# A change to a kernel

A Trainium2 kernel in raw Bass. Each change is traced through the code before it is run; then its result is given, and at the end why.

## The inputs

From the reference program:

~~~python
D_MODEL = 1024
BATCH = 1
SEQ = 256
DEPTH = 2
DEC_BATCH = 8
DEC_SEQ = 16
PAST_LEN = 128
CHUNK = 64
H_A = 4
DH_A = 64
H_B = 4
DK_B = 64
DV_B = 128
GATE_RANK = 16
GATE_TAU = 16.0
GLA_BLOCK = 64
H_C = 4
DH_C = 64
H_IDX = 4
D_IDX = 64
TOPK_MAX = 256
D_FF = 2816
SB_BLOCK = 128
DSA_BLOCK = 64
MACARON_W = 0.5
EPS = 1e-6
MIX_WIDTH = H_A * DH_A + H_B * DV_B + H_C * DH_C
IN_COLS = (H_A * DH_A, H_A * DH_A, H_A * DH_A,
           H_B * DK_B, H_B * DK_B, H_B * DV_B, H_B * DV_B, GATE_RANK,
           H_C * DH_C, DH_C, DH_C, H_IDX * D_IDX, D_IDX, H_IDX)
D_IN = sum(IN_COLS)
SPLIT_POINTS = tuple(int(v) for v in np.cumsum(IN_COLS)[:-1])
kernel_name = 'hybrid_stream_encoder_step'
_drawn_inputs = setup_inputs
def setup_inputs(seed: int = 0) -> dict:
    key = jax.random.key(seed)
    ks = jax.random.split(key, 24)
    nrm = lambda k, shape, s: jax.random.normal(k, shape, jnp.float32) * s
    return {
        'x_prompt': nrm(ks[0], (BATCH, SEQ, D_MODEL), 1.0),
        'x_sample': nrm(ks[1], (DEC_BATCH, DEC_SEQ, D_MODEL), 1.0),
        'cache_k_sb': nrm(ks[2], (DEPTH, DEC_BATCH, PAST_LEN, H_A, DH_A), 1.0),
        'cache_v_sb': nrm(ks[3], (DEPTH, DEC_BATCH, PAST_LEN, H_A, DH_A), 1.0),
        'cache_k_dsa': nrm(ks[4], (DEPTH, DEC_BATCH, PAST_LEN, DH_C), 1.0),
        'cache_v_dsa': nrm(ks[5], (DEPTH, DEC_BATCH, PAST_LEN, DH_C), 1.0),
        'cache_k_idx': nrm(ks[6], (DEPTH, DEC_BATCH, PAST_LEN, D_IDX), 1.0),
        'state_gla': nrm(ks[7], (DEPTH, DEC_BATCH, H_B, DK_B, DV_B), 0.5),
        'c_prompt': nrm(ks[8], (BATCH, D_MODEL), 1.0),
        'c_sample': nrm(ks[9], (DEC_BATCH, D_MODEL), 1.0),
        'w_ada': nrm(ks[10], (DEPTH, D_MODEL, 9 * D_MODEL), 0.5 * D_MODEL ** -0.5),
        'b_ada': nrm(ks[11], (DEPTH, 9 * D_MODEL), 0.01),
        'norm_gains': 1.0 + nrm(ks[12], (DEPTH, 6, D_MODEL), 0.05),
        'w_ffn1_in': nrm(ks[13], (DEPTH, D_MODEL, 2 * D_FF), D_MODEL ** -0.5),
        'w_ffn1_out': nrm(ks[14], (DEPTH, D_FF, D_MODEL), D_FF ** -0.5),
        'w_ffn2_in': nrm(ks[15], (DEPTH, D_MODEL, 2 * D_FF), D_MODEL ** -0.5),
        'w_ffn2_out': nrm(ks[16], (DEPTH, D_FF, D_MODEL), D_FF ** -0.5),
        'w_in': nrm(ks[17], (DEPTH, D_MODEL, D_IN), D_MODEL ** -0.5),
        'w_gla_gate': nrm(ks[18], (DEPTH, GATE_RANK, H_B * DK_B), GATE_RANK ** -0.5),
        'b_gla_gate': nrm(ks[19], (DEPTH, H_B * DK_B), 0.1),
        'gla_norm': 1.0 + nrm(ks[20], (DEPTH, H_B * DV_B), 0.05),
        'w_out': nrm(ks[21], (DEPTH, MIX_WIDTH, D_MODEL), MIX_WIDTH ** -0.5),
    }
def setup_inputs(seed=0):
    import zlib
    import numpy as np
    out = dict(_drawn_inputs(seed))
    spreads = {}
    factors = {}
    for name, (base, spread) in spreads.items():
        noise = np.random.default_rng([zlib.crc32(name.encode()), seed]).standard_normal(out[name].shape)
        drawn = base * np.exp(spread * noise) if base else spread * noise
        out[name] = __import__('jax').numpy.asarray(drawn.astype(out[name].dtype))
    for name, factor in factors.items():
        out[name] = (out[name] * factor).astype(out[name].dtype)
    return out
~~~

## The kernel

This version passes the check below. Parts that the changes do not touch are left out, as marked.

~~~python
from contextlib import ExitStack
import concourse.bass as bass
from concourse import mybir
ALU = mybir.AluOpType
ACT = mybir.ActivationFunctionType
F32 = mybir.dt.float32
F32R = mybir.dt.float32r
AX = mybir.AxisListType.X
P = 128
EPS = 1e-6
MACARON_W = 0.5
GATE_TAU = 16.0
# ... lines 13 to 18 left out
        self.sem = ctx.enter_context(nc.semaphore(name))
        self.per_layer, self.step, self.start, self.before = per_layer, step, start, before
    def credit(self, engine):
        engine.sem_inc(self.sem, self.start)
    def at(self, layer, n):
        return layer * (self.per_layer * self.step) + (n * self.step + (self.start + self.before * self.step))
def encoder_program(nc, T):
    x_prompt, x_sample = T["x_prompt"], T["x_sample"]
    _, SEQ, D = x_prompt.shape
    B, S, _ = x_sample.shape
    DEPTH, _, PAST, HA, DH = T["cache_k_sb"].shape
# ... lines 30 to 37 left out
    NP, NS = SEQ, B * S
    N = NP + NS
    TT = N // P
    KD = D // P
# ... lines 42 to 45 left out
    NK = PAST + 2 * S
    PAIRS = B // 2
# ... lines 48 to 52 left out
    NU = 24
# ... lines 54 to 60 left out
    U_WIN = U_F1OUT + KF // 2
    U_WOUT = U_WIN + NU // 2
# ... lines 63 to 93 left out
        earlier = [k for k in range(m) if ada_order[k] == ada_order[m]]
# ... lines 95 to 97 left out
    with ExitStack() as ctx:
# ... lines 99 to 110 left out
        act_hi = place("act_hi", [P, KD, N], F32R)
        act_lo = place("act_lo", [P, KD, N], F32R)
# ... lines 113 to 126 left out
        ident = place("ident", [P, P])
# ... lines 128 to 185 left out
        own_tok = [spare_tok[:], gate_tok[:, 0, :], gate_tok[:, 1, :]]
# ... lines 187 to 230 left out
        sb_swT = put("sb_swT", [P, PAIRS, P])
        gstate_new = put("gstate_new", [P, B, 2, DV])
        put = overlay(tile_at(VA))
        keep_s = put("keep_s", [P, PAIRS, NK])
# ... lines 235 to 251 left out
        ps = ctx.enter_context(nc.psum_tensor("ps", [P, 8, 512], F32))
        def sig(name, per_layer, step=1, start=0, before=0):
            return Signal(ctx, nc, name, per_layer, step, start, before)
        sem = lambda name: ctx.enter_context(nc.semaphore(name))
# ... lines 256 to 292 left out
        sample_tr = sig("sample_tr", 3, before=1)
        prompt_tr = sig("prompt_tr", 3 * 4, before=4)
        y_ready = sig("y_ready", 3 * KD)
        act_ready = sig("act_ready", 3 * KD)
# ... lines 297 to 299 left out
        gate_read = sig("gate_read", 6)
# ... lines 301 to 329 left out
        keep_ready = sig("keep_ready", 5)
# ... lines 331 to 339 left out
        wt_tr = sig("wt_tr", 5)
        wt_ready = sig("wt_ready", 5)
        pv_mm = sig("pv_mm", 6)
        mix_hi = sig("mix_hi", 3)
        mix_lo = sig("mix_lo", 3)
# ... lines 345 to 373 left out
        def sample_view(rows, h, bank):
            return ps[rows, bank, :].rearrange("p (b c h t) -> p c h b t", c=2, h=2, t=S)[:, :, h, :, :]
        def gla_banks(h):
            c, e = h // 2, h % 2
# ... lines 378 to 383 stand in the diff
        KA_BANK = (2, 3, 0, 1)
        TM_BANK = (2, 3, 0, 2, 3, 0)
        def per_seq(component):
            return mod[:, component, :, 1:NSEQ].unsqueeze(3).broadcast_to([P, KD, B, S])
# ... lines 388 to 396 left out
        def prompt_chunk(f):
            return ps[:, PT_BANK[f // 2], (f % 2) * NP:(f % 2) * NP + NP]
# ... lines 399 to 485 left out
        def _(pool):
# ... lines 487 to 531 left out
            for l in range(DEPTH):
# ... lines 533 to 586 left out
                pool.wait_ge(act_ready.sem, act_ready.at(l, 2 * KD))
# ... lines 588 to 608 left out
                pool.tensor_tensor(k_out, k_out, k, ALU.mult).then_inc(k_out_ready.sem, 1)
                pool.tensor_tensor(k_in[:], k_in[:], k, ALU.mult)
                pool.tensor_tensor(q_in, q_in, q, ALU.mult).then_inc(qk_ready.sem, 1)
# ... lines 612 to 644 left out
                for h in range(HB):
# ... lines 646 to 649 left out
                    pool.tensor_tensor(gla_out[:, h, :], gla_out[:, h, :], U[:, RB + h, :], ALU.mult).then_inc(gla_gated.sem, 1)
# ... lines 651 to 669 left out
        def _(act):
# ... lines 671 to 681 left out
            def ada(n, bank=ADA_BANK, rows=ada_rows):
                act.wait_ge(ada_used, n * 4 + 4)
                act.wait_ge(ada_tr, n)
                act.activation(rows[:], ps[:, bank, 0:256], ACT.Copy).then_inc(ada_rows_ready, 1)
            def ada_pair(n):
                act.wait_ge(ada_used, 4 * n + 8)
                act.wait_ge(ada_tr, n)
                act.activation(ada_rows[:], ps[:, ADA_BANK, 0:256], ACT.Copy).then_inc(ada_rows_ready, 1)
                act.activation(ada_rows_b[:], ps[:, ADA_BANK_B, 0:256], ACT.Copy).then_inc(ada_rows_ready, 1)
# ... lines 691 to 695 left out
            act.activation(first_hi[:], w_raw[0][:], ACT.Copy).then_inc(hi_ready.sem, 1)
            ada(1)
            for l in range(DEPTH):
                def split_hi(u, slot):
                    act.wait_ge(raw_landed[slot].sem, raw_landed[slot].at(l, 0) + (u // 2 + 1) * 32)
                    act.wait_ge(unit_used.sem, unit_used.at(l, 0) + (u - 1))
                    act.activation(w_hi[slot][:], w_raw[slot][:], ACT.Copy).then_inc(hi_ready.sem, 1)
                def split_first_hi(u, units_done):
                    act.wait_ge(raw_landed[u % 2].sem, raw_landed[u % 2].at(l, 0) + (u // 2 + 1) * 32)
                    act.wait_ge(unit_used.sem, unit_used.at(l, units_done))
                    act.activation(first_hi[:], w_raw[u % 2][:], ACT.Copy).then_inc(hi_ready.sem, 1)
                def split_hi_in_loop(j, u):
# ... lines 708 to 710 left out
                    act.activation(w_hi[slot][:], w_raw[slot][:], ACT.Copy).then_inc(hi_ready.sem, 1)
                def modulate(nth):
# ... lines 713 to 716 left out
                    for f in range(KD):
# ... lines 718 to 721 left out
                        act.activation(y[:, f, :], prompt_chunk(f), ACT.Identity, scale=scale, bias=shift).then_inc(y_ready.sem, 1)
# ... lines 723 to 780 left out
                def w_in_unit(n, meanwhile=None):
# ... lines 782 to 785 left out
                    act.activation(U[:, WIN_TILES[n], :], ps[:, win_bank(n), 0:N], ACT.Copy).then_inc(u_even.sem, 1)
# ... lines 787 to 794 left out
                def copy_kvi():
                    act.wait_ge(kvi_tr.sem, kvi_tr.at(l, 1))
                    act.activation(TM[:, 0:2, TM_KV:TM_W], ps[:, 4, :].rearrange("p (t n) -> p t n", n=256), ACT.Copy)
                    act.activation(TM[:, 2, TM_KV:TM_W], ps[:, 5, 0:256], ACT.Copy).then_inc(kvi_ready.sem, 1)
                    for n, dst in ((1, ki_dup), (0, kc_dup)):
                        act.wait_ge(dup_mm.sem, dup_mm.at(l, n + 1))
                        act.activation(dst[:], ps[:, 6 + n, 0:N], ACT.Copy).then_inc(dup_ready.sem, 1)
# ... lines 802 to 806 left out
                def copy_dsa_keys():
                    for g in range(4):
                        act.wait_ge(kt_tr.sem, kt_tr.at(l, g + 1))
                        act.activation((kcT, kiT)[g // 2][:, 4 * (g % 2):4 * (g % 2) + 4, :],
                                       ps[:, (6, 7, 4, 5)[g], :].rearrange("p (b k) -> p b k", k=P), ACT.Copy).then_inc(kt_ready.sem, 1)
# ... lines 812 to 828 left out
                def decays_and_dsa_weights():
# ... lines 830 to 837 left out
                    act.activation(dsa_swT[:, 0:2, :], ps[:, 4:6, N:N + P], ACT.Copy).then_inc(dsa_act_copied.sem, 1)
                def new_weights(bank, ready):
                    for i in range(PAIRS):
                        rows = slice(32 * i, 32 * i + 32)
                        ins = act.activation(snT[rows, i, :], ps[rows, bank, 0:P], ACT.Copy)
                    ins.then_inc(ready.sem, 1)
                def copy_new_and_values():
                    act.wait_ge(dsa_tr.sem, dsa_tr.at(l, HA + 1))
# ... lines 846 to 864 left out
                def mix_prompts(c):
                    act.wait_ge(pv_mm.sem, pv_mm.at(l, 3 + c + 1))
                    act.activation(act_hi[:, c, 0:NP], ps[:, SB_PV_BANK + c, 0:NP], ACT.Copy).then_inc(mix_hi.sem, 1)
# ... lines 868 to 874 left out
                def copy_tm(n):
                    g, t = n // TT, n % TT
                    act.wait_ge(tm_tr.sem, tm_tr.at(l, n + 1))
                    act.activation(TM[:, t, 512 * g:512 * g + 512], ps[:, TM_BANK[n], :], ACT.Copy).then_inc(tm_copied.sem, 1)
# ... lines 879 to 894 left out
                act.activation(act_hi[:, 6:8, :], dsa_out[:], ACT.Copy).then_inc(dsa_hi.sem, 1)
                for h in range(HA):
                    act.wait_ge(z_mm.sem, z_mm.at(l, 5 + h + 1))
                    act.activation(keep[:, h, :], ps[:, 4 + h, 0:N], ACT.Sigmoid, scale=-QSCALE).then_inc(keep_ready.sem, 1)
# ... lines 899 to 901 left out
                act.activation(keep_s[:, 0:3, :], ps[:, 0, 0:3 * NK].rearrange("p (i k) -> p i k", k=NK), ACT.Sigmoid, scale=-QSCALE)
                act.activation(keep_s[:, 3, :], ps[:, 1, 0:NK], ACT.Sigmoid, scale=-QSCALE).then_inc(keep_ready.sem, 1)
                def copy_turned(h):
                    act.wait_ge(wt_tr.sem, wt_tr.at(l, h + 1))
                    act.activation(sb_wT[:, h, :], ps[:, SB_TURN_BANK[h], 0:N], ACT.Copy).then_inc(wt_ready.sem, 1)
                def square_and_scale(h):
                    act.wait_ge(gla_mm.sem, gla_mm.at(l, h + 1))
                    prompt, sample = gla_banks(h)
                    act.activation(gla_sqs[h][:, 0:NP], prompt, ACT.Square)
                    act.activation(gla_sqs[h][:, NP:N], sample, ACT.Square).then_inc(gla_sq.sem, 1)
                    gain = params_t[:, 120 + h:121 + h]
                    act.activation(gla_out[:, h, 0:NP], prompt, ACT.Identity, scale=gain)
                    act.activation(gla_out[:, h, NP:N], sample, ACT.Identity, scale=gain).then_inc(gla_copied.sem, 1)
# ... lines 915 to 920 left out
                square_and_scale(2)
                square_and_scale(3)
                mix_prompts(0)
                mix_prompts(1)
                act.wait_ge(wt_tr.sem, wt_tr.at(l, 5))
                act.activation(sb_swT[:], ps[:, 2, :].rearrange("p (i r) -> p i r", r=P), ACT.Copy)
                new_weights(3, wt_ready)
                for h in range(HB):
                    act.wait_ge(gla_mean_mm.sem, gla_mean_mm.at(l, h + 1))
                    act.activation(gla_stds[h], ps[:, 4 + h, 0:N], ACT.Sqrt, bias=eps_col).then_inc(gla_std.sem, 1)
                split_hi(U_WOUT + 1, (U_WOUT + 1) % 2)
                mix_samples()
                for h in range(HB):
                    act.wait_ge(gla_f32.sem, gla_f32.at(l, h + 1))
                    act.activation(act_hi[:, 2 + h, :], gla_out[:, h, :], ACT.Copy).then_inc(gla_hi.sem, 1)
                    if h == 1:
                        split_hi(U_WOUT + 2, (U_WOUT + 2) % 2)
                split_hi(U_WOUT + 3, (U_WOUT + 3) % 2)
                act.wait_ge(gla_lo.sem, gla_lo.at(l, HB))
                split_first_hi(U_F2IN, U_WOUT + 1)
# ... lines 941 to 959 left out
        def _(dve):
# ... lines 961 to 965 left out
            dve.tensor_copy(silu_cT[:], ps[:, 6, 0:KD * 32].rearrange("p (f n) -> p f n", n=32)).then_inc(cT_ready, 1)
# ... lines 967 to 969 left out
            def norm_x(k):
                dve.reciprocal(st(k, X_RSTD), st(k, X_STD))
                dve.drain()
                dve.tensor_scalar(own_tok[TILES[k]], x[:, TILES[k], :], st(k, X_RSTD), None, ALU.mult).then_inc(x_normed.sem, 1)
# ... lines 974 to 976 left out
            def ada(n, component, bias_at, bank=ADA_BANK_B):
# ... lines 978 to 980 left out
                for j in range(2):
                    ins = dve.tensor_tensor(dst[:, :, j, :],
                                            ps[:, bank, j * P:(j + 1) * P].rearrange("p (q s) -> p q s", q=4)[:, :, 0:NSEQ],
                                            bias[:, :, j].unsqueeze(2).broadcast_to([P, 4, NSEQ]), ALU.add)
                ins.then_inc(mod_ready, 1)
            def fold_gain(component, gain_at):
                norm, role = component // 3, component % 3
                m = mod[:, component, :, :]
                gain = params_t[:, gain_at:gain_at + KD].unsqueeze(2).broadcast_to([P, KD, NSEQ])
                if role == 1:
                    return dve.scalar_tensor_tensor(out=m, in0=m, scalar=1.0, in1=gain, op0=ALU.add, op1=ALU.mult)
                return dve.scalar_tensor_tensor(out=m, in0=m, scalar=1.0 if norm == 1 else MACARON_W, in1=gain,
                                                op0=ALU.mult, op1=ALU.mult)
            samples_4d = lambda t: t.rearrange("p (f b t) -> p f b t", f=KD, t=S)
            def scale_samples(nth):
                dve.wait_ge(sample_tr.sem, sample_tr.at(0, nth))
                dve.tensor_tensor(samples_4d(own_tok[2]), samples_4d(ps[:, 4:6, :].rearrange("p a n -> p (a n)")),
                                  per_seq(3 * (nth % 3) + 1), ALU.mult)
                dve.drain()
            def shift_samples(nth):
                dve.tensor_tensor(samples_4d(own_tok[2]), samples_4d(own_tok[2]), per_seq(3 * (nth % 3)), ALU.add)
# ... lines 1002 to 1008 left out
            dve.tensor_tensor(first_lo[:], w_raw[0][:], first_hi[:].bitcast(F32), ALU.subtract).then_inc(lo_ready.sem, 1)
            ada(1, 0, P)
            dve.drain()
            for l in range(DEPTH):
                def split_lo(g, slot):
                    dve.wait_ge(hi_ready.sem, hi_ready.at(l, 1) + g)
                    dve.tensor_tensor(w_lo[slot][:], w_raw[slot][:], w_hi[slot][:].bitcast(F32), ALU.subtract).then_inc(lo_ready.sem, 1)
                def split_first_lo(u):
                    dve.wait_ge(hi_ready.sem, hi_ready.at(l, u + 1))
                    dve.tensor_tensor(first_lo[:], w_raw[u % 2][:], first_hi[:].bitcast(F32), ALU.subtract).then_inc(lo_ready.sem, 1)
                def modulate_samples(nth):
                    if l > 0 or nth > 0:
                        scale_samples(3 * l + nth)
                    shift_samples(nth)
                def split_samples():
                    tok = own_tok[2].rearrange("p (f n) -> p f n", f=KD)
# ... lines 1025 to 1035 stand in the diff
                    wait_y(dve, l, nth, k)
                    dve.tensor_tensor(own_tok[tile][:, 512:1024], y_half(tile, 1), gate[:, 512:1024], ALU.mult).then_inc(y_right_gated.sem, 1)
                    dve.wait_ge(y_left_squared.sem, y_left_squared.at(l, TT * nth + k + 1))
                    dve.tensor_scalar(st(k, LEFT_MEAN), st(k, LEFT_SUM), EPS, None, ALU.add).then_inc(y_left_mean.sem, 1)
                    dve.tensor_tensor(own_tok[tile][:, 0:512], y_half(tile, 0), gate[:, 0:512], ALU.mult)
# ... lines 1041 to 1043 left out
                    dve.scalar_tensor_tensor(out=x[:, tile, :], in0=own_tok[tile], scalar=st(k, Y_RSTD), in1=x[:, tile, :],
                                             op0=ALU.mult, op1=ALU.add).then_inc(x_ready.sem, 1)
# ... lines 1046 to 1059 left out
                def spread_gate(nth):
                    dve.drain()
                    dve.tensor_copy(spare_tok[:].rearrange("p (f b t) -> p f b t", f=KD, t=S), per_seq(3 * nth + 2)).then_inc(gate_spread.sem, 1)
                def read_gate(nth, n):
                    dve.wait_ge(gate_tr.sem, gate_tr.at(l, 2 * nth + n + 1))
                    dve.tensor_copy(gate_tok[:, n, :], ps[:, 6:8, :].rearrange("p a n -> p (a n)")).then_inc(gate_read.sem, 1)
                    dve.drain()
                def hidden(u0, h0, j, s):
                    split_lo(j + (u0 + s + 1), (u0 + s + 1) % 2)
                    dve.wait_ge(silu_ready.sem, silu_ready.at(l, h0 + s + 1) + j)
                    dve.tensor_tensor(hid_f32[:], silu_g[:, s % 2, :], ps[:, IN_BANK[s % 2] + 1, 0:N], ALU.mult)
# ... lines 1071 to 1075 left out
                    dve.tensor_tensor(hid_lo[:, chunk, :], one, hid_hi[:, chunk, :].bitcast(F32), ALU.subtract).then_inc(hidden_ready.sem, 1)
# ... lines 1077 to 1082 left out
                gain_of = lambda component: 72 + KD * (component // 3 * 2 + (component % 3 == 2))
# ... lines 1084 to 1114 left out
                def proj_out(u0, units, nth):
                    with dve.Fori(0, (units - 3) // 2) as i:
                        for s in range(2):
                            split_lo(i * 2 + (u0 + s + 1), (u0 + s + 1) % 2)
                    spread_gate(nth)
                    read_gate(nth, 0)
# ... lines 1121 to 1129 stand in the diff
                    four_hidden(U_F1IN, 0, i * 4, lambda: ada(i + (n0 - 1), i + (component - 1), i * 8 + (8 * component - 8)))
                done = 4 * groups
# ... lines 1132 to 1144 left out
                modulate_samples(1)
                split_samples()
                split_prompts(1)
                def w_in_unit(n, meanwhile=None):
                    split_lo(U_WIN + n + 1, (U_WIN + n + 1) % 2)
# ... lines 1150 to 1153 left out
                def block_diagonal(dst, tile):
                    for c in range(2):
                        for h in range(2):
                            rows = slice(64 * h, 64 * h + 64)
                            ins = dve.tensor_copy(dst[c][rows, :, 16 * h:16 * h + 16],
                                                  U[rows, tile + c, NP:N].rearrange("p (b t) -> p b t", t=S))
                    return ins
                def mix_low_prompts(c):
                    dve.wait_ge(mix_hi.sem, mix_hi.at(l, c + 1))
                    dve.tensor_tensor(act_lo[:, c, 0:NP], ps[:, SB_PV_BANK + c, 0:NP], act_hi[:, c, 0:NP].bitcast(F32),
                                      ALU.subtract).then_inc(mix_lo.sem, 1)
                def mix_low_samples():
                    dve.wait_ge(mix_hi.sem, mix_hi.at(l, 3))
                    for h in range(2):
                        rows = slice(64 * h, 64 * h + 64)
                        v = lambda t: t[rows, 0:2, NP:N].rearrange("p c (b t) -> p c b t", t=S)
                        ins = dve.tensor_tensor(v(act_lo), sample_view(rows, h, SB_SAMPLE_BANK), v(act_hi).bitcast(F32), ALU.subtract)
                    ins.then_inc(mix_lo.sem, 1)
# ... lines 1172 to 1230 left out
                def select_own_weights():
                    prompt_rounds(5)
                    dve.wait_ge(wsel_mm.sem, wsel_mm.at(l, 1))
                    dve.tensor_tensor(w_sel[:].rearrange("p (i k) -> p i k", k=32), ps[:, 6, 0:P].rearrange("p (i k) -> p i k", k=32),
                                      own_step[:].unsqueeze(1).broadcast_to([P, PAIRS, 32]), ALU.mult).then_inc(wsel_ready.sem, 1)
                    prompt_rounds(6)
                def read_sample_scores():
                    dve.wait_ge(score_s_mm.sem, score_s_mm.at(l, 1))
                    dve.tensor_copy(score[:, N:N + PAST], ps[:, 7, 0:PAST])
                    dve.tensor_tensor(score[:, N + PAST:N + NK], ps[:, 7, PAST:NK], other_seq[:], ALU.add).then_inc(score_s_read.sem, 1)
                    dve.drain()
                def prompt_logits():
# ... lines 1243 to 1250 left out
                    dve.tensor_scalar(small[:, 8:16], small[:, 8:16], -QSCALE, None, ALU.mult).then_inc(neg_max_ready.sem, 1)
# ... lines 1252 to 1255 left out
                def prompt_weights():
# ... lines 1257 to 1259 left out
                    dve.tensor_scalar(small[:, 16:20], small[:, 16:20], -QSCALE, None, ALU.mult).then_inc(neg_max_ready.sem, 1)
# ... lines 1261 to 1269 left out
                def sample_weights():
# ... lines 1271 to 1273 left out
                    dve.tensor_tensor(dsa_sw[:], dsa_sw[:], small[:, 32:36].unsqueeze(2).broadcast_to([P, PAIRS, NK]),
                                      ALU.mult).then_inc(weights_ready.sem, 1)
                def copy_dsa_weights():
                    copy_sb_keys(2)
                    copy_sb_keys(3)
                    dve.wait_ge(dsa_tr.sem, dsa_tr.at(l, HA))
# ... lines 1280 to 1301 left out
                dve.tensor_scalar(off[:], left[:], TAKEN_BELOW, LOGIT_OFF, ALU.is_gt, ALU.mult).then_inc(off_ready.sem, 1)
# ... lines 1303 to 1319 left out
                for n in range(NBP):
                    for c in range(2):
# ... lines 1322 to 1324 left out
                        else:
                            end = LP * n + LP - 1
                            ins = dve.scalar_tensor_tensor(out=states[:, n, c, :], in0=states[:, n - 1, c, :],
                                                           scalar=decay[:, c, end:end + 1], in1=kv, op0=ALU.mult, op1=ALU.add)
# ... lines 1329 to 1333 left out
                for h in range(HA):
                    dve.wait_ge(keep_ready.sem, keep_ready.at(l, h + 1))
# ... lines 1336 to 1338 left out
                    for a, b, at in ((0, P, 0), (P, N, P + 1)):
                        dve.tensor_tensor_scan(rest[:, h, at:at + b - a][:, ::-1], keep[:, h, a:b][:, ::-1], ones_row[:, 0:b - a],
                                               1.0, ALU.mult, ALU.mult)
                    dve.drain()
                    for a, b, at in ((0, P, 0), (P, N, P + 1)):
                        ins = dve.tensor_tensor(keep[:, h, a:b], rest[:, h, at + 1:at + 1 + b - a], rest[:, h, at:at + b - a], ALU.subtract)
                    ins.then_inc(weights_ready.sem, 1)
                dve.wait_ge(keep_ready.sem, keep_ready.at(l, 5))
                dve.tensor_tensor(keep_s[:, :, PAST:NK], keep_s[:, :, PAST:NK], sb_mask[:].unsqueeze(1).broadcast_to([P, PAIRS, 32]), ALU.max)
                dve.drain()
                for i in range(PAIRS):
                    dve.tensor_tensor_scan(rest_s[:, i, 0:NK][:, ::-1], keep_s[:, i, :][:, ::-1], ones_row[:, 0:NK], 1.0, ALU.mult, ALU.mult)
                dve.drain()
                dve.tensor_tensor(keep_s[:], rest_s[:, :, 1:NK + 1], rest_s[:, :, 0:NK], ALU.subtract).then_inc(weights_ready.sem, 1)
                def invert_gla_std(h):
                    dve.wait_ge(gla_std.sem, gla_std.at(l, h + 1))
                    dve.reciprocal(gla_stds[h], gla_stds[h])
                    dve.drain()
                def gla_low(h):
                    dve.wait_ge(gla_hi.sem, gla_hi.at(l, h + 1))
                    dve.tensor_tensor(act_lo[:, 2 + h, :], gla_out[:, h, :], act_hi[:, 2 + h, :].bitcast(F32),
                                      ALU.subtract).then_inc(gla_lo.sem, 1)
                dve.wait_ge(dsa_hi.sem, dsa_hi.at(l, 1))
                dve.tensor_tensor(act_lo[:, 6:8, :], dsa_out[:], act_hi[:, 6:8, :].bitcast(F32), ALU.subtract).then_inc(dsa_lo.sem, 1)
# ... lines 1363 to 1369 stand in the diff
                    for c in range(2):
                        end = NP + S * b + S - 1
                        ins = dve.scalar_tensor_tensor(out=gstate_new[:, b, c, :], in0=gstate[:, b, c, :],
                                                       scalar=decay[:, c, end:end + 1],
                                                       in1=ps[:, 4 + b // 2, (b % 2 * 2 + c) * P:(b % 2 * 2 + c + 1) * P],
                                                       op0=ALU.mult, op1=ALU.add)
# ... lines 1376 to 1382 stand in the diff
                    dve.wait_ge(gla_gated.sem, gla_gated.at(l, h + 1))
                    dve.tensor_tensor(gla_out[:, h, :], gla_out[:, h, :], gla_stds[h], ALU.mult).then_inc(gla_f32.sem, 1)
                    if h >= 1:
                        gla_low(h - 1)
                gla_low(HB - 1)
                dve.wait_ge(rows_stored.sem, rows_stored.at(l, 10))
# ... lines 1389 to 1401 stand in the diff
                        add_gap2()
                    four_hidden(U_F2IN, KF, 0, after_first)
# ... lines 1404 to 1422 left out
        def _(pe):
# ... lines 1424 to 1427 left out
            for f in range(KD):
                m = pe.transpose(ps[:, 6, 32 * f:32 * f + 32], c_rows[:, f * P:(f + 1) * P], ident[0:32, 0:32])
# ... lines 1430 to 1438 stand in the diff
                    m = pe.transpose(prompt_chunk(f)[:, t * P:(t + 1) * P], own_tok[t][:, f * P:(f + 1) * P], ident[:])
                return m
            for k, tile in enumerate(TILES):
# ... lines 1442 to 1444 left out
                elif tile == 0:
                    transpose_prompts(0, range(KD))
# ... lines 1447 to 1465 left out
            def ada_transpose(n, bank=ADA_BANK_B, rows=ada_rows):
                pe.wait_ge(ada_rows_ready, n + 1)
                for j in range(2):
                    m = pe.transpose(ps[:, bank, j * P:(j + 1) * P], rows[:, j * P:(j + 1) * P], ident[:])
# ... lines 1470 to 1480 left out
            for l in range(DEPTH):
# ... lines 1482 to 1487 left out
                def column_tiles(bank, hi, lo, ats, stride, nth, midway=None):
                    for f in range(KD):
                        if f == KD // 2 and midway is not None:
                            midway()
                        pe.wait_ge(act_ready.sem, act_ready.at(l, nth * KD + f + 1))
# ... lines 1493 to 1515 left out
                def tile_products(slot, tile, src_hi, src_lo, chunk, kc, first, last):
                    tok = slice(tile * P, (tile + 1) * P)
                    a, al = src_hi[:, chunk, tok], src_lo[:, chunk, tok]
                    cols = [slice(kc * 1024 + half * 512, kc * 1024 + half * 512 + 512) for half in range(2)]
# ... lines 1520 to 1526 left out
                def gates_to_tokens(nth, n):
# ... lines 1528 to 1530 left out
                    else:
                        pe.wait_ge(gate_read.sem, gate_read.at(l, 2 * nth + 1))
                        pe.wait_ge(gate_spread.sem, gate_spread.at(l, nth + 1))
                    for f in range(KD):
                        rows = mod[:, 3 * nth + 2, f, 0:1].broadcast_to([P, P]) if n == 0 else spare_tok[:, f * P:(f + 1) * P]
                        m = pe.transpose(ps[:, 6 + f // 4, (f % 4) * P:(f % 4 + 1) * P], rows, ident[:])
                    m.then_inc(gate_tr.sem, 1)
                def last_two(u, chunks, src_hi, src_lo, nth, ready, turn_gates=None):
# ... lines 1539 to 1551 left out
                    products(0, 2).then_inc(unit_used.sem, 1)
                    products(1, 1).then_inc(y_done.sem, 1)
                    if nth == 2 and l == LAST:
# ... lines 1555 to 1564 stand in the diff
                    pe.wait_ge(x_normed.sem, x_normed.at(l, TT * nth + 3))
                    for g in range(4):
                        transpose_prompts(1, (2 * g, 2 * g + 1)).then_inc(prompt_tr.sem, 1)
# ... lines 1568 to 1585 left out
                def after_first_f1():
                    pe.wait_ge(params_landed.sem, params_landed.at(l, 1))
                    pe.transpose(ps[:, 0, 0:P], params[:], ident[:]).then_inc(params_tr.sem, 1)
                    if l == 0:
                        pe.wait_ge(consts_ready, 1)
                        pe.matmul(ps[:, 1, 0:32], spread[0:32, :], sb_mask_c[:], start=True, stop=True)
                        pe.matmul(ps[:, 1, 32:64], spread[0:32, :], ident[0:32, 0:32], start=True, stop=True).then_inc(const_mm, 1)
                    else:
                        ada_transpose_pair(N_GAP3)
                def after_first_f2():
                    if l < LAST:
                        pe.wait_ge(head_landed.sem, head_landed.at(l, 1))
                        pe.matmul(ps[:, 1, 0:24], head, ident[0:24, 0:24], start=True, stop=True).then_inc(head_tr.sem, 1)
# ... lines 1599 to 1654 left out
                def scores_prompt(h, bank, q_tile, key, done):
# ... lines 1656 to 1658 left out
                    pe.matmul(ps[:, bank, P:N], U[rows, q_tile + c, P:NP], key(c)[rows, 0:NP], start=True, stop=True).then_inc(done.sem, 1)
# ... lines 1660 to 1678 left out
                def turn_dsa_keys():
                    pe.wait_ge(idx_relu.sem, idx_relu.at(l, HA))
# ... lines 1681 to 1686 left out
                def index_samples():
                    pe.wait_ge(kt_ready.sem, kt_ready.at(l, 4))
                    pe.wait_ge(bd_ready.sem, bd_ready.at(l, 1))
                    scores_samples([qi_bd[:, c, :, :] for c in range(2)], lambda c, b: kiT[:, b, :],
                                   lambda c, i: ki_dup[:, NP + 32 * i:NP + 32 * i + 32], first_bank=4).then_inc(idx_s_mm.sem, 1)
                    pe.matmul(ps[:, 6, 0:P], head_rows[WI_ROW:WI_ROW + 4, :], U[WI_ROW:WI_ROW + 4, KI, NP:N], start=True, stop=True).then_inc(wsel_mm.sem, 1)
# ... lines 1693 to 1707 left out
                def dsa_samples():
                    pe.wait_ge(dsa_added.sem, dsa_added.at(l, 1))
                    scores_samples([qc_bd[:, c, :, :] for c in range(2)], lambda c, b: kcT[:, b, :],
                                   lambda c, i: kc_dup[:, NP + 32 * i:NP + 32 * i + 32], off, first_bank=4).then_inc(z_mm.sem, 1)
# ... lines 1712 to 1720 left out
                def turn_new_weights(sw, bank, done):
                    for i in range(PAIRS):
                        m = pe.matmul(ps[32 * i:32 * i + 32, bank, 0:P], sw[:, i, PAST:NK], ident[:], start=True, stop=True)
                    m.then_inc(done.sem, 1)
# ... lines 1725 to 1785 left out
                for kind, tiles in enumerate(((0, 1), (2,))):
                    for t in tiles:
                        for h in range(HB):
                            e, c = h % 2, h // 2
                            rows = slice(64 * e, 64 * e + 64)
# ... lines 1791 to 1794 left out
                def key_values(banks, tile, halves):
                    for half in range(2):
                        for c in range(2):
                            for e in range(2):
                                for g in range(4):
                                    rows = slice(32 * g, 32 * g + 32)
                                    at = (half * 2 + c) * P
                                    m = pe.matmul(ps[64 * e:64 * e + 64, banks + g, at:at + P],
# ... lines 1803 to 1809 left out
                for h in range(HA):
                    if h % 2 == 0:
                        pe.wait_ge(att_ready.sem, att_ready.at(l, h // 2 + 1))
                    scores_prompt(h, 4 + h, QA, lambda c: U[:, KA + c, :], z_mm)
                def turn_weights(h):
                    pe.wait_ge(weights_ready.sem, weights_ready.at(l, 5 + h + 1))
# ... lines 1816 to 1825 stand in the diff
                            prompt, sample = gla_banks(h)
                            out = prompt[:, t * P:(t + 1) * P] if t < 2 else sample
                            pe.matmul(out, TM[:, t, TM_VB + h * P:TM_VB + (h + 1) * P],
                                      att[:, t, h * P:(h + 1) * P], start=(t != 1 and e == 0), stop=False, skip_group_check=True)
                    for b in range(B):
                        out = ps[:, 5 + 2 * c, 0:2 * NS].rearrange("p (e n) -> p e n", e=2)[:, :, S * b:S * b + S]
                        pe.matmul(out, gstate[:, b, c, :], q_dec[:, c, :, NP + S * b:NP + S * b + S],
# ... lines 1833 to 1836 left out
                scores_samples(qa_bd, lambda c, b: kaT[:, c, b, :], lambda c, i: U[:, KA + c, NP + 32 * i:NP + 32 * i + 32]).then_inc(z_mm.sem, 1)
# ... lines 1838 to 1842 left out
                        m = pe.matmul(out, states[:, n - 1, c, :], q_dec[:, c, :, LP * n:LP * n + LP],
                                      start=False, stop=(n == NBP - 1), skip_group_check=True)
                    m.then_inc(gla_mm.sem, 2)
# ... lines 1846 to 1853 stand in the diff
                    pe.transpose(ps[:, 2, i * P:(i + 1) * P], keep_s[:, i, 0:PAST], ident[:])
                turn_new_weights(keep_s, 3, wt_tr)
                for h in range(HB):
                    pe.wait_ge(gla_copied.sem, gla_copied.at(l, h // 2 * 2 + 2))
                    pe.matmul(ps[:, 4 + h, 0:N], ones_v[:], gla_sqs[h], start=True, stop=True).then_inc(gla_mean_mm.sem, 1)
                pe.wait_ge(wt_ready.sem, wt_ready.at(l, 5))
                pe.wait_ge(v_cache_landed[1].sem, v_cache_landed[1].at(l, 1))
                sample_values(SB_SAMPLE_BANK, sb_swT, lambda c, b: va_past[:, b, P * c:P * c + P],
                              lambda c: TM[:, 2, TM_VA + P * c:TM_VA + P * c + P], 2)
                pe.wait_ge(gla_std.sem, gla_std.at(l, HB))
# ... lines 1864 to 1871 stand in the diff
                        m = tile_products(U_WOUT % 2, tile, act_hi, act_lo, WOUT_CHUNKS[0] + kc, kc, kc == 0, False)
                m.then_inc(unit_used.sem, 1)
                gates_to_tokens(1, 0)
                split_ready(U_WOUT + 1)
                for kc in range(2):
                    for tile in TILES:
                        m = tile_products((U_WOUT + 1) % 2, tile, act_hi, act_lo, WOUT_CHUNKS[1] + kc, kc, False, False)
# ... lines 1879 to 1881 left out
                last_two(U_WOUT + 2, WOUT_CHUNKS[2:4], act_hi, act_lo, 1, gla_ready, lambda: gates_to_tokens(1, 1))
# ... lines 1883 to 1924 left out
~~~

## The check

Each version is built for the chip and then run in the instruction-level simulator with its race detector on. The run must end, and the outputs must be finite and agree with the reference within bounds. A version can fail by a data race, a semaphore race, a deadlock, NaN or inf, wrong values, a read of memory that it has not written, or a refusal by the build. The simulator fills memory that was never written with NaN and refuses most reads of bytes that still belong to an earlier tile.

## Change 1, to the kernel above

~~~diff
--- before.py
+++ after.py
@@ -378,6 +378,7 @@
             return ps[:, 4 + 2 * c, e * NP:(e + 1) * NP], ps[:, 5 + 2 * c, e * NS:(e + 1) * NS]
         def sample_logits(i):
             return ps[:, 4 + i, 0:NK]
+        SAMPLE_BANKS, SAMPLE_BANKS_F2 = (4, 5), (4, 7)
         DSA_PV_BANK, SB_PV_BANK = 5, 0
         DSA_SAMPLE_BANK, SB_SAMPLE_BANK = 4, 3
         SB_TURN_BANK = (2, 3, 0, 1)
@@ -1025,11 +1026,45 @@
                     dve.tensor_copy(act_hi[:, :, NP:N], tok)
                     dve.drain()
                     dve.tensor_tensor(act_lo[:, :, NP:N], tok, act_hi[:, :, NP:N].bitcast(F32), ALU.subtract)
+                def split_prompt(nth, f):
+                    dve.wait_ge(y_ready.sem, y_ready.at(l, nth * KD + f + 1))
+                    dve.tensor_tensor(act_lo[:, f, 0:NP], y[:, f, :], act_hi[:, f, 0:NP].bitcast(F32),
+                                      ALU.subtract).then_inc(act_ready.sem, 1)
                 def split_prompts(nth):
                     for f in range(KD):
-                        dve.wait_ge(y_ready.sem, y_ready.at(l, nth * KD + f + 1))
-                        dve.tensor_tensor(act_lo[:, f, 0:NP], y[:, f, :], act_hi[:, f, 0:NP].bitcast(F32),
-                                          ALU.subtract).then_inc(act_ready.sem, 1)
+                        split_prompt(nth, f)
+                half_of = lambda a: slice(a * KD // 2, (a + 1) * KD // 2)
+                half_tok = lambda a: own_tok[2][:, a * 512:(a + 1) * 512]
+                def scale_half(nth, a):
+                    dve.wait_ge(sample_tr.sem, sample_tr.at(0, 3 * l + nth))
+                    four = lambda t: t.rearrange("p (f b t) -> p f b t", f=KD // 2, t=S)
+                    dve.tensor_tensor(four(half_tok(a)), four(ps[:, SAMPLE_BANKS_F2[a], :]), per_seq(3 * nth + 1)[:, half_of(a)], ALU.mult)
+                    dve.drain()
+                def shift_half(nth, a):
+                    four = half_tok(a).rearrange("p (f b t) -> p f b t", f=KD // 2, t=S)
+                    dve.tensor_tensor(four, four, per_seq(3 * nth)[:, half_of(a)], ALU.add)
+                    dve.drain()
+                def high_half(a):
+                    dve.tensor_copy(act_hi[:, half_of(a), NP:N], half_tok(a).rearrange("p (f n) -> p f n", f=KD // 2))
+                    dve.drain()
+                def low_half(a):
+                    dve.tensor_tensor(act_lo[:, half_of(a), NP:N], half_tok(a).rearrange("p (f n) -> p f n", f=KD // 2),
+                                      act_hi[:, half_of(a), NP:N].bitcast(F32), ALU.subtract)
+                def split_all_by_halves(nth):
+                    shift_half(nth, 0)
+                    high_half(0)
+                    low_half(0)
+                    split_prompt(nth, 0)
+                    if nth == 2:
+                        scale_half(nth, 1)
+                    split_prompt(nth, 1)
+                    shift_half(nth, 1)
+                    split_prompt(nth, 2)
+                    high_half(1)
+                    split_prompt(nth, 3)
+                    low_half(1)
+                    for f in range(4, KD):
+                        split_prompt(nth, f)
                 def gate_y(nth, k):
                     tile = TILES[k]
                     gate = gate_tok[:, tile // 2, :]
@@ -1121,9 +1156,12 @@
                     split_lo(u0 + units - 2, (u0 + units - 2) % 2)
                     read_gate(nth, 1)
                     split_lo(u0 + units - 1, (u0 + units - 1) % 2)
-                modulate_samples(0)
-                split_samples()
-                split_prompts(0)
+                if l == 0:
+                    split_all_by_halves(0)
+                else:
+                    modulate_samples(0)
+                    split_samples()
+                    split_prompts(0)
                 n0, component, groups = N_F1[l], LOOP_F1[l][1], LOOP_F1[l][2]
                 four_hidden(U_F1IN, 0, 0, read_params)
                 with dve.Fori(1, groups) as i:
@@ -1363,7 +1401,6 @@
                 mix_low_prompts(0)
                 mix_low_prompts(1)
                 invert_gla_std(0)
-                invert_gla_std(1)
                 mix_low_samples()
                 dve.wait_ge(kv_mm.sem, kv_mm.at(l, 2))
                 for b in range(B):
@@ -1376,7 +1413,7 @@
                 ins.then_inc(states_ready.sem, 1)
                 split_lo(U_WOUT + 1, (U_WOUT + 1) % 2)
                 for h in range(HB):
-                    if h >= 2:
+                    if h >= 1:
                         invert_gla_std(h)
                     if h == 2:
                         split_lo(U_WOUT + 2, (U_WOUT + 2) % 2)
@@ -1389,13 +1426,12 @@
                 dve.wait_ge(states_stored.sem, states_stored.at(l, 4))
                 spread_gate(1)
                 read_gate(1, 0)
+                split_lo(U_WOUT + 3, (U_WOUT + 3) % 2)
                 read_gate(1, 1)
-                split_lo(U_WOUT + 3, (U_WOUT + 3) % 2)
                 split_first_lo(U_F2IN)
                 renorm(1)
-                modulate_samples(2)
-                split_samples()
-                split_prompts(2)
+                scale_half(2, 0)
+                split_all_by_halves(2)
                 if l < LAST:
                     def after_first():
                         read_head()
@@ -1430,9 +1466,9 @@
             m.then_inc(cT_mm, 1)
             pe.wait_ge(head_landed.sem, head_landed.at(0, 0))
             pe.matmul(ps[:, 7, 384:408], head, ident[0:24, 0:24], start=True, stop=True).then_inc(head_tr.sem, 1)
-            def transpose_samples():
+            def transpose_samples(banks=SAMPLE_BANKS):
                 for f in range(KD):
-                    m = pe.transpose(ps[:, 4 + f // 4, (f % 4) * P:(f % 4 + 1) * P], own_tok[2][:, f * P:(f + 1) * P], ident[:])
+                    m = pe.transpose(ps[:, banks[f // 4], (f % 4) * P:(f % 4 + 1) * P], own_tok[2][:, f * P:(f + 1) * P], ident[:])
                 m.then_inc(sample_tr.sem, 1)
             def transpose_prompts(t, chunks):
                 for f in chunks:
@@ -1555,10 +1591,10 @@
                         products(1, 2).then_inc(unit_used.sem, 1)
                         return
                     pe.wait_ge(x_normed.sem, x_normed.at(l, TT * nth + 1))
-                    transpose_samples()
+                    pe.wait_ge(gate_read.sem, gate_read.at(l, 2 * nth + 2))
+                    transpose_samples(SAMPLE_BANKS_F2 if nth == 1 else SAMPLE_BANKS)
                     products(1, 2).then_inc(unit_used.sem, 1)
                     n = (N_GAP1[l], N_GAP2[l], N_GAP3)[nth]
-                    pe.wait_ge(gate_read.sem, gate_read.at(l, 2 * nth + 2))
                     ada_quarters(n, range(4))
                     pe.wait_ge(x_normed.sem, x_normed.at(l, TT * nth + 2))
                     transpose_prompts(0, range(KD))
@@ -1816,10 +1852,10 @@
                     for j in range(3):
                         m = pe.transpose(ps[:, SB_TURN_BANK[h], j * P:(j + 1) * P], keep[:, h, j * P:(j + 1) * P], ident[:])
                     m.then_inc(wt_tr.sem, 1)
-                pe.wait_ge(keep_ready.sem, keep_ready.at(l, HA))
                 pe.wait_ge(gstate_landed.sem, gstate_landed.at(l, 2))
                 pe.wait_ge(q_dec_ready.sem, q_dec_ready.at(l, 1))
                 for c in range(2):
+                    pe.wait_ge(keep_ready.sem, keep_ready.at(l, 2 * c + 2))
                     for t in range(TT):
                         for e in range(2):
                             h = 2 * c + e
@@ -1846,8 +1882,8 @@
                 pe.wait_ge(keep_ready.sem, keep_ready.at(l, 5))
                 turn_weights(2)
                 turn_weights(3)
-                pe.wait_ge(wt_ready.sem, wt_ready.at(l, 4))
                 for c in range(2):
+                    pe.wait_ge(wt_ready.sem, wt_ready.at(l, 2 * c + 2))
                     prompt_values(sb_wT, SB_PV_BANK, c, lambda t, h: TM[:, t, TM_VA + 64 * h:TM_VA + 64 * h + 64])
                 pe.wait_ge(weights_ready.sem, weights_ready.at(l, 10))
                 for i in range(PAIRS):
@@ -1864,8 +1900,10 @@
                 key_values(4, lambda half: 2, 2)
                 split_ready(U_WOUT)
                 pe.wait_ge(dsa_lo.sem, dsa_lo.at(l, 1))
-                pe.wait_ge(mix_lo.sem, mix_lo.at(l, 3))
-                for tile in (0, 1, 2):
+                pe.wait_ge(mix_lo.sem, mix_lo.at(l, 2))
+                for tile in (1, 0, 2):
+                    if tile == 0:
+                        pe.wait_ge(mix_lo.sem, mix_lo.at(l, 3))
                     if tile == 2:
                         pe.wait_ge(states_ready.sem, states_ready.at(l, NBP + 1))
                     for kc in range(2):
~~~

### Trace

1. The hunks, in order.
 - Adds `SAMPLE_BANKS, SAMPLE_BANKS_F2 = (4, 5), (4, 7)`.
 - DVE gains half-tile helpers over `own_tok[2]`, `act_hi`, `act_lo`, `mod`, and PSUM banks 4 and 7; `split_prompt` increments `act_ready`.
 - For nth 0, layer 0 uses the halves and other layers use the old path.
 - `invert_gla_std(1)` moves into the head loop (`gla_std`, `gla_stds[1]`).
 - `split_lo(U_WOUT + 3)` moves ahead of `read_gate(1, 1)`; nth 2 uses the halves.
 - `transpose_samples` takes banks.
 - PE's `gate_read` wait moves ahead of the sample transposes, which use banks 4 and 7 when nth is 1.
 - PE's `keep_ready` wait of 4 becomes `2 * c + 2` (banks 4 to 7).
 - PE's `wt_ready` wait of 4 becomes `2 * c + 2` (banks 0 and 1, `sb_wT`).
 - w_out tile order becomes 1, 0, 2, with `mix_lo` waits of 2 and then 3.

2. Shapes of the halves. KD is 8, so `half_of(0)` is 0:4 and `half_of(1)` is 4:8. `half_tok(a)` has 512 columns, that is 4 chunks of B*S = 128. One bank holds 512 fp32, which matches `ps[:, SAMPLE_BANKS_F2[a], :]`. `per_seq` is [P, 8, 8, 16], sliced to [P, 4, 8, 16]. Each instruction takes at most one PSUM input. Shapes close.

3. Does `act_ready` still cover the sample columns? PE waits `act_ready.at(l, nth * KD + f + 1)` for chunk f. Chunks 0 to 3 need `low_half(0)`, issued before `split_prompt(nth, 0)`. Chunks 4 to 7 need `low_half(1)`, issued before `split_prompt(nth, 4)`. DVE is a strict FIFO according to the Trainium skill's engine-queue text, and both high halves are drained before being read. In the middle, scale 1, `split_prompt(1)`, shift 1, `split_prompt(2)`, high 1 stay ordered by the drains in `scale_half` and `shift_half`. At layer 0, nth 0, the scale is skipped just as `modulate_samples(0)` skipped it. Closed.

4. Sample transposes into bank 7. `sample_tr` has before=1, so `at(0, 3 * l + 2)` is 3l+3 increments: the initial one, three for each earlier layer, and this layer's after nth 0 and nth 1. The count agrees. The gate text in banks 6 and 7 is read under `gate_read.at(l, 2 * nth + 2)`, now waited before the transposes. Could the earlier wait deadlock? PE already waits `x_normed.at(l, TT * nth + 1)`, and on DVE `read_gate(nth, 1)` comes before the renorm that yields it, so no new dependency appears. Whether PT_BANK, ADA_BANK, ADA_BANK_B or IN_BANK touches bank 7 before `scale_half(2, 1)` reads it is in lines left out; it stays open.

5. `split_lo(U_WOUT + 3)` before `read_gate(1, 1)`. It waits for `hi_ready`, from ACT's `split_hi(U_WOUT + 3, ...)`, which waits `unit_used.at(l, 0) + (U_WOUT + 2)`, that is units through U_WOUT+1. PE finishes those before `last_two(U_WOUT + 2, ...)`, and unit U_WOUT+1 does not need the second gate read. No cycle, and the order of `lo_ready` increments is unchanged. Closed.

6. `invert_gla_std(1)` in the loop. It waits `gla_std` 2, inverts, drains, and then comes `gla_out * gla_stds[1]`. The inversion still precedes its one printed use. Closed.

7. `keep_ready` at `2 * c + 2`. Logits of head h are in bank 4+h, and `keep[:, h, :]` reads that bank and increments `keep_ready`. For c = 0, `gla_banks(0)` and `gla_banks(1)` use banks 4 and 5, whose readers are heads 0 and 1: a wait of 2 suffices. For c = 1, banks 6 and 7 need 4, and 4 is waited. ACT's keep loop holds nothing but its wait and the sigmoid, so the smaller count loses no other ACT event. Closed.

8. `wt_ready` at `2 * c + 2`. Two things could need this wait: the data in `sb_wT`, and the banks the product writes.
 - Data: c = 0 plausibly uses heads 0 and 1, which a count of 2 covers if `copy_turned` runs in head order.
 - Banks: `SB_TURN_BANK = (2, 3, 0, 1)`, so `turn_weights(2)` transposes head 2 into bank 0 and `turn_weights(3)` transposes head 3 into bank 1.
 - ACT empties them: `act.activation(sb_wT[:, h, :], ps[:, SB_TURN_BANK[h], 0:N], ACT.Copy).then_inc(wt_ready.sem, 1)`. In head order, heads 0, 1, 2 and 3 raise the count to 1, 2, 3 and 4.
 - `prompt_values(sb_wT, SB_PV_BANK, c, ...)` has `SB_PV_BANK = 0`, and its result is read as `ps[:, SB_PV_BANK + c, 0:NP]`: bank 0 for c = 0, bank 1 for c = 1.

 At c = 0 PE waits for `wt_ready` 2, which says only that banks 2 and 3 were copied out. It then writes bank 0, columns 0:256, whose reader is `copy_turned(2)` over columns 0:384. That read is announced only by count 3. For c = 1 the wait of 4 arrives after bank 0 has been written.

9. Does another edge order that read before the write? PE's last steps before c = 0 are `keep_ready` 5, `turn_weights(2)` and `turn_weights(3)`. `turn_weights` waits only for `weights_ready.at(l, 5 + h + 1)`. For head 3 that is raised by DVE after `keep_ready` 4, an ACT sigmoid that does not depend on the head 2 copy. `keep_ready` 5 is raised by the `keep_s` sigmoid and cannot imply the copy either: the copy waits `wt_tr` 3, which PE raises only after passing `keep_ready` 5. So every printed edge into PE predates the copy. The body of `prompt_values` is left out; a head-dependent wait inside it is not shown. The old wait of 4 supplied exactly this ordering.

10. What the machine may do. Head 3's scan on DVE may give ACT time to copy bank 0, so values can come out right in some timings. Nothing enforces that. The Trainium skill's PSUM page says that a TensorE write and a ScalarE read of one bank and quadrant at once is a collision, and that access must be semaphore-guarded by bank and quadrant.

11. w_out order 1, 0, 2. `mix_lo` 2 covers banks 0 and 1; the third increment covers DVE's read of `SB_SAMPLE_BANK` 3 in `mix_low_samples`. Tile 1 now starts after count 2. If tile 1 accumulates in bank 3 this races as well; the tile-to-bank lines are left out, so it stays open. Tile 0 waits for 3 and tile 2 for `states_ready`, as needed.

12. Weighing. The bank 0 fault follows from printed constants and waits, occurs in each layer, and does not depend on timing for a detector that checks ordering. It also comes before the w_out tiles of step 11. Bank 7 sharing and tile 1's banks are only possible faults. The forecast is a data race in PSUM bank 0 between PE's `prompt_values` for c = 0 and ACT's `copy_turned(2)`.

Verdict before the run: it fails with a data race (chance of passing: 5 in 100).

### Result

The version failed with a data race.

~~~text
PsumBankConflict: PSUM bank conflict (core 0): PE WRITE(ps) and the earlier Activation READ(ps) both use PSUM bank 0, partitions 0-31, and nothing orders them: the earlier instruction is Activation instruction #217 and engine PE is only synchronized with Activation instructions through #208.
Prior Instruction I-1691 : ACT Activation wait:S[wt_tr]>=3 out=[dt.float32@sb_wT_136_set+768:[[1536, 128], [1, 384]]] in=[dt.float32@ps_set:[[4096, 128], [1, 384]], 0, 1, 0] func=ActivationFunctionType.Copy  update:S[wt_ready]++1
Current Instruction I-7129 :  PE Matmult wait:S[wt_ready]>=2 out=[dt.float32@ps_set:[[4096, 64], [1, 128]]] in=[dt.float32@sb_wT_136_set:[[1536, 128], [1, 128]], dt.float32@TM_106_set+256:[[3840, 128], [1, 64]]] start_tensor_calc=True stop_tensor_calc=True tile_size=(128, 64) tile_position=(0, 0) 
~~~

## Trying a fix

Steps 8 and 9 found it: PE's matmul, waiting `wt_ready` 2, meets Activation #217, head 2's copy from bank 0 after `wt_tr` 3, while PE is synchronized only through #208. Product c reuses bank c, so the wait must count head 2 + c: `c + 3`, leaving c = 0 early.

~~~diff
--- before.py
+++ after.py
@@ -1884,5 +1884,5 @@
                 turn_weights(3)
                 for c in range(2):
-                    pe.wait_ge(wt_ready.sem, wt_ready.at(l, 2 * c + 2))
+                    pe.wait_ge(wt_ready.sem, wt_ready.at(l, c + 3))
                     prompt_values(sb_wT, SB_PV_BANK, c, lambda t, h: TM[:, t, TM_VA + 64 * h:TM_VA + 64 * h + 64])
                 pe.wait_ge(weights_ready.sem, weights_ready.at(l, 10))
~~~

Count 3 orders head 2's bank 0 copy before c = 0, and count 4 orders head 3's bank 1 copy before c = 1; both are already reached without these products, so no deadlock is added. A hidden fault may remain: tile 1 would race with `mix_low_samples` if it used bank 3, though the split `mix_lo` waits suggest banks 0 and 1. Bank 7 reuse is likely safe. Chance of passing: 84 in 100.

The patched version passed the check.

The run reported no race on banks 0 and 1; no chip ran it. The patch cures the fault. It gives up the overlap of the c = 0 product with head 2's copy and keeps it with head 3's. Restoring the wait of 4 would also do, but gives up both. The forecast's views of tile 1's banks and bank 7 guess at left-out lines; the pass fits them, but no run tested those hunks alone.

## Why change 1 failed

The rule is on the Trainium skill's PSUM page: two engines must be ordered before they use one PSUM bank and quadrant. Before the change, the wait `wt_ready.at(l, 4)` ahead of the loop protected both products.

A chip could be harmed too. The page says that a ScalarE read colliding with a TensorE write mostly gets wrong data and raises an error; a write that lands before the copy overwrites part of head 2's turned weights.

The trace in hindsight. Steps 8 and 9 decided it, and both hold.

Step 8 assumed "if `copy_turned` runs in head order"; the copy's `wt_tr` 3 and its offset 768, which is 2 x 384, bear that out for head 2. Step 9 left the body of `prompt_values` unseen; the message shows the matmul waiting only on `wt_ready` 2.

Step 4's bank 7 doubt and step 11's tile 1 doubt rested on left-out lines. The patched version keeps `SAMPLE_BANKS_F2` and the tile order 1, 0, 2, and its run reported no conflict from either; the lines that would explain why are not printed.

To carry over. When one wait on a shared counter is split into smaller per-step waits, check the PSUM banks each step overwrites as well as the data it reads: list which earlier reader empties each bank and at which count.
